# A change to a kernel

A Trainium2 kernel in raw Bass. Each change is traced through the code before it is run; then its result is given, and at the end why.

## The inputs

From the reference program:

~~~python
D_MODEL = 1024
BATCH = 1
SEQ = 256
DEPTH = 1
DEC_BATCH = 1
DEC_SEQ = 32
PAST_LEN = 256
CHUNK = 64
HEAD_DIM = 64
ATTN_SCALE = HEAD_DIM ** -0.5
A_HEADS = 4
A_WIDTH = A_HEADS * HEAD_DIM
A_PREV_CHUNKS = 8
A_REACH = A_PREV_CHUNKS * CHUNK
A_REL_CLIP = 128
B_HEADS = 8
B_KV_HEADS = 2
B_GROUP = B_HEADS // B_KV_HEADS
B_WIDTH = B_HEADS * HEAD_DIM
B_KV_WIDTH = B_KV_HEADS * HEAD_DIM
B_WINDOW = 128
B_PREV_CHUNKS = B_WINDOW // CHUNK
T5_BUCKETS = 32
T5_MAX_DISTANCE = 128
C_CH = D_MODEL // 4
CONV_W = 31
MIX_WIDTH = A_WIDTH + B_WIDTH + C_CH
IN_PROJ_WIDTH = 3 * A_WIDTH + B_WIDTH + 2 * B_KV_WIDTH + 2 * C_CH
SPLIT_POINTS = (A_WIDTH, 2 * A_WIDTH, 3 * A_WIDTH, 3 * A_WIDTH + B_WIDTH,
                3 * A_WIDTH + B_WIDTH + B_KV_WIDTH, 3 * A_WIDTH + B_WIDTH + 2 * B_KV_WIDTH)
N_EXPERTS = 32
TOP_K = 4
D_FF = D_MODEL
SWIGLU_LIMIT = 7.0
SWIGLU_ALPHA = 1.702
EXPERT_BLOCK = 128
DEEPNORM_ALPHA = (2 * DEPTH) ** 0.25
DEEPNORM_BETA = (8 * DEPTH) ** -0.25
~~~

The reference program's inputs, by name, type and shape:

~~~text
x_prompt: float32 [1, 256, 1024]
x_sample: float32 [1, 32, 1024]
cache_a_k: float32 [1, 1, 256, 4, 64]
cache_a_v: float32 [1, 1, 256, 4, 64]
cache_b_k: float32 [1, 1, 128, 2, 64]
cache_b_v: float32 [1, 1, 128, 2, 64]
state_conv: float32 [1, 1, 30, 256]
c_prompt: float32 [1, 1024]
c_sample: float32 [1, 1024]
w_in: float32 [1, 1024, 2048]
w_out: float32 [1, 1024, 1024]
rel_bias_a: float32 [1, 257, 4]
t5_bias: float32 [32, 8]
sinks: float32 [1, 8]
conv_w: float32 [1, 31, 256]
conv_b: float32 [1, 256]
conv_ln_g: float32 [1, 256]
conv_ln_b: float32 [1, 256]
w_ada: float32 [1, 1024, 6144]
b_ada: float32 [1, 6144]
ln_g: float32 [1, 2, 1024]
ln_b: float32 [1, 2, 1024]
w_router: float32 [1, 1024, 32]
b_router: float32 [1, 32]
w_e_in: float32 [1, 32, 1024, 2048]
b_e_in: float32 [1, 32, 2048]
w_e_out: float32 [1, 32, 1024, 1024]
b_e_out: float32 [1, 32, 1024]
~~~

## The kernel

This version passes the check below. Parts that the changes do not touch are left out, as marked.

~~~python
import math
from contextlib import ExitStack
import numpy as np
import concourse.bass as bass
from concourse import mybir
F32 = mybir.dt.float32
BF16 = mybir.dt.bfloat16
I32 = mybir.dt.int32
ALU = mybir.AluOpType
ACT = mybir.ActivationFunctionType
AX_X = mybir.AxisListType.X
P = 128
D = 1024
DK = D // P
SEQ, DEC, PAST = 256, 32, 256
NTOK = SEQ + DEC
TS = [128, 128, 32]
T0 = [0, 128, 256]
GROUP = [0, 0, 1]
CHUNK = 64
HD = 64
SCALE = HD ** -0.5
AH, BH = 4, 8
A_CLIP = 128
BCACHE = 128
SA_K, SB_K = PAST + DEC, BCACHE + DEC
T5_BUCKETS, T5_MAX = 32, 128
C_CH = 256
CONV_W = 31
PADW = CONV_W - 1
U_S = PADW + SEQ
U_LEN = U_S + PADW + DEC
Y_LEN = U_LEN - PADW
NE, TOPK = 32, 4
SLOTS = 64
LIMIT = 7.0
SW_ALPHA = 1.702
ALPHA = 2 ** 0.25
EPS = 1e-5
NEG = -1e30
EXT = 512
EXT_0 = 384
def t5_runs():
    rel = np.arange(EXT) - EXT_0
    nb = T5_BUCKETS // 2
    exact = nb // 2
    n = np.abs(rel)
    nf = np.maximum(n, 1).astype(np.float32)
    large = exact + (np.log(nf / exact) / math.log(T5_MAX / exact) * (nb - exact)).astype(np.int32)
    large = np.minimum(large, nb - 1)
    bucket = np.where(rel > 0, nb, 0) + np.where(n < exact, n, large)
    cuts = [0] + [j for j in range(1, EXT) if bucket[j] != bucket[j - 1]] + [EXT]
    return [(a, b, int(bucket[a])) for a, b in zip(cuts, cuts[1:])]
def hybrid_streaming_encoder_step(nc, x_prompt, x_sample, cache_a_k, cache_a_v, cache_b_k, cache_b_v, state_conv,
# ... lines 55 to 60 left out
    with ExitStack() as ctx:
        def sb(name, shape, dt=F32):
            return ctx.enter_context(nc.sbuf_tensor(name, shape, dt))
        def sem(name):
            return ctx.enter_context(nc.semaphore(name))
        W1 = [sb("w1_even", [P, DK * 2 * D]), sb("w1_odd", [P, DK * 2 * D])]
# ... lines 67 to 69 left out
        XY = sb("xy", [P, 3, D])
        HB = sb("hb", [P, 3584])
        B3 = sb("b3", [96, 3 * D], BF16)
        MT = sb("mt", [P, 4096])
        hT = MT[:, 0:2304].rearrange("p (k t) -> p k t", k=DK)
        h2row = MT[:, 2304:3328]
        modr = MT[0:34, 2304:3328].rearrange("p (s n) -> p s n", s=2)
        bada = XY[64:98, 2, :].rearrange("p (s n) -> p s n", s=2)
        va_c = MT[:, 3328:3840].rearrange("p (t c) -> p t c", t=2)
        vb_c = MT[:, 3840:3968]
        xT, glu, gsig, sg, act, aT, outb, lin = (MT[:, 512 * j:512 * (j + 1)] for j in range(8))
        hb = HB[:, 0:3072].bitcast(BF16).rearrange("p (t j d) -> p t j d", t=2, j=3)
        hb_s = HB[:, 3072:3584].bitcast(BF16)
        prob = HB[:, 0:1024].rearrange("p (s h k) -> p s h k", s=2, h=2)
        pT = HB[:, 1024:1536]
        bias_sa = HB[:, 1536:1824]
        bias_sb = HB[:, 1824:2144].rearrange("p (n k) -> p n k", n=2)
        kT_s = HB[:, 2144:2720].rearrange("p (j k) -> p j k", j=2)
        kbT_s = HB[:, 2720:2880]
        zrow = HB[:, 0:768].rearrange("p (t c) -> p t c", t=3)
        zsig = HB[:, 768:1536].rearrange("p (t c) -> p t c", t=3)
        ring = W1[1][:, 0:8192].rearrange("p (s k n) -> p s k n", s=2, k=4)
        qkT = W1[1][:, 8192:10784].rearrange("p (j t) -> p j t", j=9)
        vtok = W1[1][:, 10784:11936].rearrange("p (t c) -> p t c", t=3)
        ktok = W1[1][:, 11936:13088].rearrange("p (t c) -> p t c", t=3)
        bias_b = W1[1][:, 13088:15136].rearrange("p (h k) -> p h k", h=BH)
        bias_a = W1[1][:, 15136:16160].rearrange("p (h k) -> p h k", h=AH)
        g1b = W1[1][:, 0:2048].rearrange("p (g d) -> p g d", g=2)
        sh2b = W1[1][:, 2048:4096].rearrange("p (g d) -> p g d", g=2)
        sc2b = W1[1][:, 4096:6144].rearrange("p (g d) -> p g d", g=2)
        lng = W1[1][:, 6144:7168]
        lnb = W1[1][:, 7168:8192]
        hb_mid = W1[1][0:32, 15136:15648].bitcast(BF16)
        h2rows = [h2row, W1[1][:, 13088:14112], W1[1][:, 14112:15136]]
        cs = W2[0:64, 0:256]
        ka_c = W2[:, 256:768].rearrange("p (t c) -> p t c", t=2)
# ... lines 106 to 125 left out
        cT = sb("cT", [P, 2, DK])
        scT = sb("scT", [P, DK, 2])
        csig = sb("csig", [P, 2, DK])
        modc = sb("modc", [P, 2, 2, DK])
# ... lines 130 to 161 left out
        sel = sb("sel", [96, 2, SLOTS], BF16)
        pick = sb("pick", [P, 3, SLOTS], BF16)
        gpick = sb("gpick", [P, 3, 2 * SLOTS])
        gpickT = sb("gpickT", [P, NTOK])
        bank = [ctx.enter_context(nc.psum_tensor(f"bank{j}", [P, 512], F32)) for j in range(8)]
        ld = {n: sem(f"ld_{n}") for n in (
            "c", "x", "cs", "ka", "kb", "v", "tabs", "cb", "cln", "sinks", "be", "wr", "ext", "toep", "wout",
            "brow", "final", "x1s")}
        ld_win = [sem(f"ld_win{j}") for j in range(4)]
        ld_ada = [sem("ld_ada0"), sem("ld_ada1")]
        ld_bada = [sem("ld_bada0"), sem("ld_bada1")]
        ld_glu = [sem("ld_glu_even"), sem("ld_glu_odd")]
        ld_lin = [sem("ld_lin_even"), sem("ld_lin_odd")]
        ld_w2 = sem("ld_w2")
        st_mod = [sem("st_mod0"), sem("st_mod1")]
        st_out = sem("st_out")
        pool_chain, dve_chain, act_chain = sem("pool_chain"), sem("dve_chain"), sem("act_chain")
        consts_done, b3_done, ext_done, masks_done, cs_zero = (
            sem(n) for n in ("consts_done", "b3_done", "ext_done", "masks_done", "cs_zero"))
        csig_done, scT_done = sem("csig_done"), sem("scT_done")
        ada_done, mod_ready = sem("ada_done"), sem("mod_ready")
        tr_done, tr_used = sem("tr_done"), sem("tr_used")
        h1_ready = sem("h1_ready")
        proj_done, proj_used, gate_sig, u_ready = (sem(n) for n in ("proj_done", "proj_used", "gate_sig", "u_ready"))
        qk_copied = sem("qk_copied")
        conv_done, conv_var, conv_std, conv_z, conv_sig, conv_out = (
            sem(n) for n in ("conv_done", "conv_var", "conv_std", "conv_z", "conv_sig", "conv_out"))
        u_gated = sem("u_gated")
        kt_ready, ust_ready, ust_sent = sem("kt_ready"), sem("ust_ready"), sem("ust_sent")
        keys_ready = sem("keys_ready")
        log_done, negm_done, exp_done, prob_done = (sem(n) for n in ("log_done", "negm_done", "exp_done", "prob_done"))
        pT_done, pT_copied, o_done, o_copied = (sem(n) for n in ("pT_done", "pT_copied", "o_done", "o_copied"))
# ... lines 194 to 206 left out
        ATT = [("A", t, j) for t in range(2) for j in range(2)] + [("B", t, i) for t in range(2) for i in range(4)] \
            + [("SA", 2, 0), ("SB", 2, 0), ("SB", 2, 1)]
        NATT = len(ATT)
        PROJ = ["gg0", "ga0", "gg1", "ga1", "k0", "k1", "q0", "q1", "qb0", "qb1", "qb2", "qb3", "kb"]
        PIECE = {"g": 0, "k": 1, "q": 1, "qb": 2, "kb": 3}
        QK_AT = {"q0": 0, "q1": 1, "k0": 2, "k1": 3, "qb0": 4, "qb1": 5, "qb2": 6, "qb3": 7, "kb": 8}
        NPROJ = len(PROJ) + 3
        W_K, W_VA, W_QB, W_KB, W_VB, W_G = 256, 512, 768, 1280, 1408, 1536
        J_CS, J_KA, J_KB = 0, 1, 2
        J_M = 3
        J_H = 4
        J_Y = J_H + 6
        J_KT = J_Y + 2
        J_U = J_KT + 3
        J_Z = J_U + 1
        J_H2 = J_Z + 2
        N_OUT = 4 + 4 + 4 + 3
        def block_range(eng, i, p):
            lo = eng.value_load(cum[0:1, bass.ds(2 * i + p + 2, 1)], min_val=0, max_val=160)
            hi = eng.value_load(cum[0:1, bass.ds(2 * i + p + 3, 1)], min_val=1, max_val=160)
            return lo, hi
        def exps_through(s):
            return sum((1 if t == 2 else 2) + (kind in ("B", "SB")) for kind, t, _ in ATT[:s + 1])
        def probs_through(s):
            return sum(1 if t == 2 else 2 for _, t, _ in ATT[:s + 1])
        def logit_bank(s, h):
            return bank[(4, 2)[h] + s % 2]
        def keys_of(kind, t):
            return {"SA": SA_K, "SB": SB_K}.get(kind, P * (t + 1))
        @block.sync
        def _(sp):
            def ada_unit(u):
                pair, half = divmod(u, 2)
                if u >= 2:
                    sp.wait_ge(ada_done, u - 1)
                sp.dma_start(ring[:, u % 2], w_ada[0, 512 * half:512 * (half + 1), D * pair:D * (pair + 1)]
                             .rearrange("(k p) n -> p k n", p=P)).then_inc(ld_ada[u % 2], 16)
                if half == 0:
                    if pair >= 2:
                        sp.wait_ge(mod_ready, pair - 1)
                    for j in range(2):
                        src = b_ada[0:1, D * pair + 512 * j:D * pair + 512 * (j + 1)].to_broadcast([2, 512])
                        sp.dma_start(bada[32 * j:32 * j + 2, pair % 2, :], src).then_inc(ld_bada[pair % 2], 16)
            for u in range(4):
                ada_unit(u)
            wi = w_in[0].rearrange("(k p) n -> p k n", p=P)
            win = w1v[0]
            for piece, cols in ((0, [(W_G, 2048)]), (1, [(0, 512)]), (2, [(W_QB, W_KB)]), (3, [(W_VA, W_QB), (W_KB, W_G)])):
                for a, b in cols:
                    if piece == 2:
                        for h in range(BH):
                            to = a + HD * (2 * (h % 4) + h // 4)
                            sp.dma_start(win[:, :, to:to + HD], wi[:, :, a + HD * h:a + HD * (h + 1)]).then_inc(ld_win[piece], 16)
# ... lines 260 to 272 left out
            for j in (6, 7):
                sp.dma_start(w2v[:, j, :], wo[P * j:P * (j + 1), :]).then_inc(ld["wout"], 16)
            sp.wait_ge(ada_done, 12)
            sp.wait_ge(st_mod[0], 2 * 32)
            sp.wait_ge(st_mod[1], 2 * 32)
# ... lines 278 to 281 left out
            sp.dma_start(lnb, ln_b[0, 0:1, :].to_broadcast([P, D])).then_inc(ld["brow"], 16)
            def load_w1(par, e, half):
                src = w_e_in[0, e] if isinstance(e, int) else w_e_in[0, bass.ds(e, 1)].rearrange("a d n -> (a d) n")
                src = src.rearrange("(k p) n -> p k n", p=P)
                c = slice(D * half, D * (half + 1))
                for j in range(2):
                    sp.dma_start(w1v[par][:, 4 * j:4 * j + 4, c], src[:, 4 * j:4 * j + 4, c]).then_inc((ld_glu, ld_lin)[half][par], 16)
            def load_w2(e):
                src = w_e_out[0, e] if isinstance(e, int) else w_e_out[0, bass.ds(e, 1)].rearrange("a d n -> (a d) n")
                src = src.rearrange("(k p) n -> p k n", p=P)
                for j in range(2):
                    sp.dma_start(w2v[:, 4 * j:4 * j + 4, :], src[:, 4 * j:4 * j + 4, :]).then_inc(ld_w2, 16)
# ... lines 294 to 304 left out
            def freed(e):
                return sp.snap(sp.value_load(cum[0:1, bass.ds(e + 3, 1)], min_val=1, max_val=160) + 1,
                               min_val=2, max_val=161)
# ... lines 308 to 325 left out
            for t in range(3):
                sp.dma_start(x1_fin[0:TS[t], t, :], x1_dram[T0[t]:T0[t] + TS[t], :]).then_inc(ld["final"], 16)
            sp.dma_start(g2b[:, 0, :], mod_dram[0:1, 5 * D:6 * D].to_broadcast([P, D])).then_inc(ld["final"], 16)
            sp.dma_start(g2b[0:32, 1, :], mod_dram[1:2, 5 * D:6 * D].to_broadcast([32, D])).then_inc(ld["final"], 16)
# ... lines 330 to 337 left out
        def _(pool):
            count = [0]
            def link(ins):
                count[0] += 1
                ins.then_inc(pool_chain, 1)
                pool.wait_ge(pool_chain, count[0])
# ... lines 344 to 355 left out
            link(g.affine_select(out=a32, in_=a32, compare_op=ALU.not_equal, fill=1.0, base=-31,
                                 pattern=[[-32, 4], [1, 32]], channel_multiplier=1))
            link(g.affine_select(out=upper[:, :], in_=upper[:, :], compare_op=ALU.is_ge, fill=0.0, base=-1,
                                 pattern=[[1, P]], channel_multiplier=-1))
            for j in range(3):
                link(g.affine_select(out=eye3[:, :], in_=eye3[:, :], compare_op=ALU.not_equal, fill=1.0, base=-32 * j,
                                     pattern=[[-1, NE]], channel_multiplier=1))
            g.iota(iota[:, :], pattern=[[SLOTS, 5], [0, 2], [1, SLOTS]], base=0, channel_multiplier=0,
                   allow_small_or_imprecise_dtypes=True).then_inc(consts_done, 1)
            extA = MT[0:AH, 0:EXT]
            extB = MT[0:BH, EXT:2 * EXT]
            pool.wait_ge(ld["tabs"], 32)
            g.tensor_copy(extA[:, 0:256], tabA[:, 0:1].to_broadcast([AH, 256])).then_inc(ext_done, 1)
            g.tensor_copy(extA[:, 256:512], tabA[:, 0:256]).then_inc(ext_done, 1)
            for a, b, bk in t5_runs():
                g.tensor_copy(extB[:, a:b], tabB[:, bk:bk + 1].to_broadcast([BH, b - a])).then_inc(ext_done, 1)
            g.memset(uext[:, :, 0:PADW], 0.0).then_inc(masks_done, 1)
            pool.wait_ge(ld["be"], 32)
            for j in range(3):
                c = slice(D * j, D * (j + 1))
# ... lines 376 to 399 left out
        def _(eng):
            count = [0]
            a = nc.scalar
            def link(ins):
                count[0] += 1
                ins.then_inc(act_chain, 1)
                eng.wait_ge(act_chain, count[0])
            eng.dma_start(cT[:, 0, :], c_prompt[0].rearrange("(k p) -> p k", p=P), allow_slow_non_contiguous=True).then_inc(ld["c"], 16)
            eng.dma_start(cT[:, 1, :], c_sample[0].rearrange("(k p) -> p k", p=P), allow_slow_non_contiguous=True).then_inc(ld["c"], 16)
            eng.wait_ge(cs_zero, 1)
            eng.dma_start(cs[0:CONV_W, :], conv_w[0]).then_inc(ld["cs"], 16)
            eng.dma_start(cs[32:32 + PADW, :], state_conv[0, 0]).then_inc(ld["cs"], 16)
            eng.dma_start(tabA[:, :], rel_bias_a[0].rearrange("r h -> h r"), allow_slow_non_contiguous=True).then_inc(ld["tabs"], 16)
            eng.dma_start(tabB[:, :], t5_bias.rearrange("r h -> h r"), allow_slow_non_contiguous=True).then_inc(ld["tabs"], 16)
            eng.dma_start(ka_c, cache_a_k[0, 0].rearrange("(t p) h d -> p t (h d)", p=P)).then_inc(ld["ka"], 16)
            eng.dma_start(kb_c, cache_b_k[0, 0].rearrange("p h d -> p (h d)")).then_inc(ld["kb"], 16)
            eng.dma_start(XY[:, 0:2, :], x_prompt[0].rearrange("(t p) d -> p t d", p=P)).then_inc(ld["x"], 16)
            eng.dma_start(XY[0:32, 2, :], x_sample[0]).then_inc(ld["x"], 16)
            eng.dma_start(cbc[:, :], conv_b[0].rearrange("(k p) -> p k", p=P), allow_slow_non_contiguous=True).then_inc(ld["cb"], 16)
            eng.dma_start(clg, conv_ln_g[0:1, :].to_broadcast([P, C_CH])).then_inc(ld["cln"], 16)
            eng.dma_start(clb, conv_ln_b[0:1, :].to_broadcast([P, C_CH])).then_inc(ld["cln"], 16)
            eng.dma_start(nsink[:, :], sinks[0:1, :].to_broadcast([P, BH])).then_inc(ld["sinks"], 16)
            for i in range(4):
                for n in range(2):
                    eng.dma_start(nsink_s[32 * i:32 * i + 32, n:n + 1], sinks[0:1, 4 * n + i:4 * n + i + 1].to_broadcast([32, 1]))\
                       .then_inc(ld["sinks"], 16)
            eng.dma_start(be_src[:, 0:2 * D], b_e_in[0]).then_inc(ld["be"], 16)
            eng.dma_start(be_src[:, 2 * D:3 * D], b_e_out[0]).then_inc(ld["be"], 16)
            eng.dma_start(va_c, cache_a_v[0, 0].rearrange("(t p) h d -> p t (h d)", p=P)).then_inc(ld["v"], 16)
            eng.dma_start(vb_c, cache_b_v[0, 0].rearrange("p h d -> p (h d)")).then_inc(ld["v"], 16)
            eng.dma_start(wr[:, :, :], w_router[0].rearrange("(k p) e -> p k e", p=P)).then_inc(ld["wr"], 16)
            eng.dma_start(brb[:, :], b_router[0:1, :].to_broadcast([P, NE])).then_inc(ld["wr"], 16)
            for src, dst, n in ((cache_a_k, o_ak_s, PAST), (cache_a_v, o_av_s, PAST), (cache_b_k, o_bk_s, BCACHE), (cache_b_v, o_bv_s, BCACHE)):
                eng.dma_start(dst[0, 0, 0:n - DEC].rearrange("p h d -> p (h d)"), src[0, 0, DEC:n].rearrange("p h d -> p (h d)"))\
                   .then_inc(st_out, 16)
            eng.wait_ge(ld["c"], 32)
            a.activation(csig[:, :, :], cT[:, :, :], ACT.Sigmoid).then_inc(csig_done, 1)
            eng.wait_ge(ext_done, 2 + len(t5_runs()))
            eng.dma_start(ext_dram[0:AH, :], MT[0:AH, 0:EXT]).then_inc(ld["ext"], 16)
            eng.dma_start(ext_dram[AH:AH + BH, :], MT[0:BH, EXT:2 * EXT]).then_inc(ld["ext"], 16)
            eng.wait_ge(ld["ext"], 32)
            def toeplitz(first_row, start, rows, heads, step, keys):
                return bass.AP(tensor=ext_dram.tensor, offset=ext_dram.offset + first_row * EXT + start,
                               ap=[[1, rows], [step * EXT, heads], [1, keys]])
            eng.dma_start(bias_a, toeplitz(0, EXT_0 - 255, P, AH, 1, 256)).then_inc(ld["toep"], 16)
            eng.dma_start(bias_b, toeplitz(AH, EXT_0 - 255, P, BH, 1, 256)).then_inc(ld["toep"], 16)
            for i in range(4):
                eng.dma_start(bias_sa[32 * i:32 * i + 32, :], bass.AP(tensor=ext_dram.tensor, offset=ext_dram.offset + i * EXT + EXT_0 - PAST - 31,
                              ap=[[1, 32], [1, SA_K]])).then_inc(ld["toep"], 16)
                eng.dma_start(bias_sb[32 * i:32 * i + 32, :, :], toeplitz(AH + i, EXT_0 - BCACHE - 31, 32, 2, 4, SB_K)).then_inc(ld["toep"], 16)
            def store_mod(pair):
                eng.wait_ge(mod_ready, pair + 1)
                for j in range(2):
                    eng.dma_start(mod_dram[:, D * pair + 512 * j:D * pair + 512 * (j + 1)], modr[32 * j:32 * j + 2, pair % 2, :])\
                       .then_inc(st_mod[pair % 2], 16)
            for n, name in enumerate(PROJ + ["v0", "v1", "v2"]):
                eng.wait_ge(proj_done, n + 1)
# ... lines 457 to 473 left out
            for t in range(3):
                a.activation(zsig[0:TS[t], t, :], zrow[0:TS[t], t, :], ACT.Sigmoid).then_inc(conv_sig, 1)
            def dma_out(dst, src):
                eng.dma_start(dst, src).then_inc(st_out, 16)
# ... lines 478 to 489 left out
            def exps(s):
# ... lines 491 to 494 left out
                if s == 0:
                    eng.wait_ge(tr_used, J_Z + 2)
                if s >= 2:
                    eng.wait_ge(pT_done, s - 1)
# ... lines 499 to 524 left out
            for t in range(3):
# ... lines 526 to 528 left out
                eng.wait_ge(x1_ready, t + 1)
                eng.dma_start(x1_dram[T0[t]:T0[t] + n, :], XY[0:n, t, :]).then_inc(ld["x1s"], 16)
                for j in range(2):
                    eng.wait_ge(h2T_done, 2 * t + j + 1)
# ... lines 533 to 543 left out
            for t in range(3):
                n = TS[t]
                eng.wait_ge(top_done, t + 1)
                a.activation(gate[0:n, t, :], lg[0:n, t, :], ACT.Exp, bias=rs[0:n, t:t + 1]).then_inc(gexp_done, 1)
            for t in range(3):
                n = TS[t]
# ... lines 550 to 555 left out
            def moe(p, lo, hi):
                with eng.Fori(lo, hi) as n:
# ... lines 558 to 565 left out
                    eng.wait_ge(m["act"], n1)
                    a.activation(gsig, glu, ACT.Sigmoid, scale=SW_ALPHA).then_inc(m["sig"], 1)
                    eng.wait_ge(m["gT"], n2)
                    a.activation(gpickT[:, :], bank[5][:, 0:NTOK], ACT.Copy).then_inc(m["gT_copied"], 1)
# ... lines 570 to 584 left out
        def _(dve):
            v = nc.vector
            count = [0]
            def link(ins):
                count[0] += 1
                ins.then_inc(dve_chain, 1)
                dve.wait_ge(dve_chain, count[0])
# ... lines 592 to 596 left out
            link(v.memset(cumf[:, :], 0.0))
            dve.wait_ge(csig_done, 1)
            v.tensor_tensor(scT[:, :, :].rearrange("p k g -> p g k"), cT[:, :, :], csig[:, :, :], ALU.mult).then_inc(scT_done, 1)
            def used(j):
                dve.wait_ge(tr_done, j + 1)
                return bank[2 + j % 2]
            ps = used(J_CS)
            pv = ps[:, 0:128].rearrange("p (c w) -> p c w", c=2)
            link(v.tensor_copy(cwT[:, :, 0:CONV_W], pv[:, :, 0:CONV_W]))
            v.tensor_copy(uext[:, :, U_S:U_S + PADW], pv[:, :, 32:32 + PADW]).then_inc(tr_used, 1)
            ps = used(J_KA)
            v.tensor_copy(kT_s[:, :, 0:PAST], ps[:, :].rearrange("p (j k) -> p j k", j=2)).then_inc(tr_used, 1)
            ps = used(J_KB)
            v.tensor_copy(kbT_s[:, 0:BCACHE], ps[:, 0:BCACHE]).then_inc(tr_used, 1)
            def add_mod(pair):
                dve.wait_ge(ada_done, 2 * pair + 2)
                dve.wait_ge(ld_bada[pair % 2], 32 * (pair // 2 + 1))
                if pair >= 4:
                    dve.wait_ge(st_mod[pair % 2], 32)
                elif pair >= 2:
                    dve.wait_ge(tr_done, J_M + 1)
                one = 1.0 if pair in (1, 4) else 0.0
                for j in range(2):
                    r = slice(32 * j, 32 * j + 2)
                    ins = v.scalar_tensor_tensor(out=modr[r, pair % 2, :], in0=bank[pair % 2][r, :], scalar=one,
                                                 in1=bada[r, pair % 2, :], op0=ALU.add, op1=ALU.add)
                    if j == 0:
                        link(ins)
                ins.then_inc(mod_ready, 1)
            add_mod(0)
            add_mod(1)
            pv = used(J_M)[:, 0:272].rearrange("p (a q r) -> p a q r", a=2, q=4)
            for j in range(2):
                for g in range(2):
                    ins = v.tensor_copy(modc[:, :, g, 4 * j:4 * j + 4], pv[:, :, :, 32 * j + g])
                    if (j, g) != (1, 1):
                        link(ins)
            ins.then_inc(tr_used, 1)
            dve.wait_ge(tr_used, J_M + 1)
            dve.wait_ge(ld["ext"], 32)
            for t in range(3):
                for j in range(2):
                    ps = used(J_H + 2 * t + j)
                    for q in range(4):
                        k = 4 * j + q
                        ins = v.tensor_scalar(hT[:, k, T0[t]:T0[t] + TS[t]], ps[:, P * q:P * q + TS[t]],
                                              modc[:, 1, GROUP[t], k:k + 1], modc[:, 0, GROUP[t], k:k + 1], ALU.mult, ALU.add)
                        if q < 3:
                            link(ins)
                    ins.then_inc(tr_used, 1)
            dve.wait_ge(masks_done, 1)
            dve.wait_ge(ld["cb"], 16)
            for c in range(2):
                dve.wait_ge(proj_used, 2 * c + 2)
                link(v.tensor_tensor(uext[:, c, PADW:U_S], uext[:, c, PADW:U_S], yconv[:, c, 0:SEQ], ALU.mult))
                link(v.tensor_tensor(uext[:, c, U_S + PADW:U_LEN], uext[:, c, U_S + PADW:U_LEN], yconv[:, c, SEQ:NTOK], ALU.mult))
            dve.sem_inc(u_gated, 1)
            for c in range(2):
                link(v.tensor_scalar(yconv[:, c, :], uext[:, c, 0:Y_LEN], cwT[:, c, 0:1], cbc[:, c:c + 1], ALU.mult, ALU.add))
                for w in range(1, CONV_W):
                    link(v.scalar_tensor_tensor(out=yconv[:, c, :], in0=uext[:, c, w:w + Y_LEN], scalar=cwT[:, c, w:w + 1],
                                                in1=yconv[:, c, :], op0=ALU.mult, op1=ALU.add))
            dve.sem_inc(conv_done, 1)
            dve.wait_ge(ld["cln"], 32)
            psy = [bank[2 + J_Y % 2][:, 0:256], bank[2 + J_Y % 2][:, 256:512], bank[2 + (J_Y + 1) % 2][:, 0:256]]
            for t in range(3):
                n = TS[t]
                used(J_Y + (t == 2))
                link(v.bn_stats(bnst[0:n, 0, :], psy[t][0:n, :]))
                link(v.bn_aggr(cstat[0:n, t, :], bnst[0:n, 0, :]))
            v.tensor_scalar(cstat[:, :, 1], cstat[:, :, 1], EPS, None, ALU.add).then_inc(conv_var, 1)
            dve.wait_ge(conv_std, 1)
            link(v.reciprocal(cstd[:, :], cstd[:, :]))
            for t in range(3):
                n = TS[t]
                ins = v.tensor_scalar(zrow[0:n, t, :], psy[t][0:n, :], cstat[0:n, t, 0:1], cstd[0:n, t:t + 1],
                                      ALU.subtract, ALU.mult)
                if t == 0:
                    link(ins)
                else:
                    ins.then_inc(tr_used, 1)
                    dve.wait_ge(tr_used, J_Y + t)
            for t in range(3):
                n = TS[t]
                link(v.tensor_tensor(zrow[0:n, t, :], zrow[0:n, t, :], clg[0:n, :], ALU.mult))
                ins = v.tensor_tensor(zrow[0:n, t, :], zrow[0:n, t, :], clb[0:n, :], ALU.add)
                if t < 2:
                    link(ins)
            ins.then_inc(conv_z, 1)
            for t in range(3):
                ps = used(J_KT + t)
                v.tensor_copy(ktok[0:TS[t], t, :], ps[0:TS[t], 0:384]).then_inc(tr_used, 1)
                dve.wait_ge(tr_used, J_KT + t + 1)
                dve.sem_inc(kt_ready, 1)
            ps = used(J_U)
# ... lines 692 to 700 left out
            link(v.tensor_copy(hT[:, 6:8, 0:P], pv[:, 0]))
            v.tensor_copy(hT[:, 6:8, P:2 * P], pv[:, 1]).then_inc(tr_used, 1)
            ps = used(J_Z + 1)
            v.tensor_copy(hT[:, 6:8, SEQ:NTOK], ps[:, 0:64].rearrange("p (c n) -> p c n", c=2)).then_inc(tr_used, 1)
            link(v.tensor_copy(kT_s[:, :, PAST:SA_K], qkT[:, 2:4, SEQ:NTOK]))
            v.tensor_copy(kbT_s[:, BCACHE:SB_K], qkT[:, 8, SEQ:NTOK]).then_inc(keys_ready, 1)
# ... lines 707 to 739 left out
            def copy_o(s):
                kind, t, j = ATT[s]
                dve.wait_ge(o_done, s + 1)
                if t < 2:
                    ins = v.tensor_copy(hT[:, (0 if kind == "A" else 2) + j, T0[t]:T0[t] + P], bank[7][:, 0:P])
                elif kind == "SA":
                    ins = v.tensor_copy(hT[:, 0:2, SEQ:NTOK], bank[7][:, 0:64].rearrange("p (j q) -> p j q", j=2))
                else:
                    r = slice(64 * j, 64 * j + 64)
                    ins = v.tensor_copy(hT[r, 2:6, SEQ:NTOK], bank[7][r, 0:P].rearrange("p (i q) -> p i q", i=4))
                ins.then_inc(o_copied, 1)
# ... lines 751 to 760 left out
            def norm_rows(rows, gain, shift, t, var, std, n):
                for j in range(2):
                    link(v.bn_stats(bnst[0:n, j, :], rows[:, 512 * j:512 * (j + 1)]))
                link(v.bn_aggr(bnmv[0:n, :], bnst[0:n, :, :]))
                link(v.tensor_scalar(bnmv[0:n, 1:2], bnmv[0:n, 1:2], EPS, None, ALU.add))
                dve.sem_inc(var, 1)
                dve.wait_ge(std, t + 1)
                link(v.reciprocal(rstd[0:n, :], rstd[0:n, :]))
                link(v.tensor_scalar(rows, rows, bnmv[0:n, 0:1], rstd[0:n, :], ALU.subtract, ALU.mult))
                link(v.tensor_tensor(rows, rows, gain[0:n, :], ALU.mult))
                return v.tensor_tensor(rows, rows, shift[0:n, :], ALU.add)
            dve.wait_ge(ld["brow"], 8 * 16)
            for t in range(3):
# ... lines 774 to 784 left out
                link(v.tensor_tensor(h2row[0:n, :], rows, sc2b[0:n, g, :], ALU.mult))
                v.tensor_tensor(h2row[0:n, :], h2row[0:n, :], sh2b[0:n, g, :], ALU.add).then_inc(h2_ready, 1)
            dve.wait_ge(ld["wr"], 32)
            for t in range(3):
                n = TS[t]
                dve.wait_ge(lg_done, t + 1)
                L = lg[0:n, t, :]
# ... lines 792 to 832 left out
            def add_y(t, banks, sem_, val_):
                for h in range(2):
                    ins = v.tensor_tensor(XY[0:TS[t], t, 512 * h:512 * (h + 1)], bank[banks[h]][0:TS[t], :],
                                          XY[0:TS[t], t, 512 * h:512 * (h + 1)], ALU.add)
                return ins
            def moe(p, e, lo, hi):
# ... lines 839 to 849 left out
                with dve.Fori(lo, hi) as n:
# ... lines 851 to 878 left out
                    v.scalar_tensor_tensor(out=act[:, 0:256], in0=lin[:, 0:256], scalar=1.0, in1=gsig[:, 0:256],
                                           op0=ALU.add, op1=ALU.mult).then_inc(m["act_a"], 1)
                    dve.wait_ge(m["lin"], n2)
                    v.scalar_tensor_tensor(out=act[:, 256:512], in0=lin[:, 256:512], scalar=1.0, in1=gsig[:, 256:512],
                                           op0=ALU.add, op1=ALU.mult).then_inc(m["act"], 1)
                    dve.wait_ge(m["c2"], n2)
                    dve.wait_ge(m["y2"], n1)
# ... lines 886 to 897 left out
            for t in range(3):
                n, g = TS[t], GROUP[t]
                rows = x1_fin[0:n, t, :]
                dve.wait_ge(fin_y, t + 1)
                link(v.tensor_tensor(XY[0:n, t, :], XY[0:n, t, :], g2b[0:n, g, :], ALU.mult))
                link(v.scalar_tensor_tensor(out=rows, in0=rows, scalar=ALPHA, in1=XY[0:n, t, :], op0=ALU.mult, op1=ALU.add))
                norm_rows(rows, lng2, lnb2, t, fin_var, fin_std, n).then_inc(fin_ready, 1)
        @block.tensor
        def _(pe):
            mm = nc.tensor.matmul
            def job(j):
                if j >= 2:
                    pe.wait_ge(tr_used, j - 1)
                return bank[2 + j % 2]
            pe.wait_ge(consts_done, 2)
            pe.wait_ge(ld["cs"], 32)
            ps = job(J_CS)
            for c in range(2):
                ins = nc.tensor.transpose(ps[:, 64 * c:64 * c + 64], cs[:, P * c:P * (c + 1)], ident[0:64, 0:64])
            ins.then_inc(tr_done, 1)
            pe.wait_ge(ld["ka"], 16)
            ps = job(J_KA)
            for j in range(2):
                for t in range(2):
                    ins = nc.tensor.transpose(ps[:, PAST * j + P * t:PAST * j + P * (t + 1)], ka_c[:, t, P * j:P * (j + 1)], ident[:, :])
            ins.then_inc(tr_done, 1)
            pe.wait_ge(ld["kb"], 16)
            ps = job(J_KB)
            nc.tensor.transpose(ps[:, 0:P], kb_c, ident[:, :]).then_inc(tr_done, 1)
            def ada(u):
                pair, half = divmod(u, 2)
                pe.wait_ge(ld_ada[u % 2], 16 * (u // 2 + 1))
                if half == 0 and pair >= 2:
                    pe.wait_ge(mod_ready, pair - 1)
                for q in range(4):
                    k = 4 * half + q
                    for j in range(2):
                        ins = mm(bank[pair % 2][32 * j:32 * j + 2, :], scT[:, k, :], ring[:, u % 2, q, 512 * j:512 * (j + 1)],
                                 start=(k == 0), stop=(k == DK - 1))
                ins.then_inc(ada_done, 1)
            pe.wait_ge(scT_done, 1)
            for u in range(4):
                ada(u)
            pe.wait_ge(mod_ready, 2)
            ps = job(J_M)
            for pair in range(2):
                for q in range(4):
                    at = 34 * (4 * pair + q)
                    ins = nc.tensor.transpose(ps[:, at:at + 34], modr[:, pair, P * q:P * (q + 1)], ident[0:34, 0:34])
            ins.then_inc(tr_done, 1)
            pe.wait_ge(ld["x"], 32)
            for t in range(3):
                for j in range(2):
                    ps = job(J_H + 2 * t + j)
                    for q in range(4):
                        k = 4 * j + q
                        ins = nc.tensor.transpose(ps[:, P * q:P * q + TS[t]], XY[0:TS[t], t, P * k:P * (k + 1)], ident[0:TS[t], 0:TS[t]])
                    ins.then_inc(tr_done, 1)
            win = w1v[0]
            pe.wait_ge(tr_used, J_H + 6)
            for n, name in enumerate(PROJ + ["v0", "v1", "v2"]):
                ps = bank[4 + n % 2]
                if name in ("gg0", "k0", "qb0", "kb"):
                    piece = PIECE[name[:2] if name in ("qb0", "kb") else name[0]]
                    pe.wait_ge(ld_win[piece], (16, 16, 16 * BH, 32)[piece])
                if n >= 2:
                    pe.wait_ge(proj_used, n - 1)
# ... lines 965 to 987 left out
            for t in range(2):
                for c in range(2):
                    ins = nc.tensor.transpose(ps[:, 256 * t + P * c:256 * t + P * (c + 1)], yconv[:, c, P * t:P * (t + 1)], ident[:, :])
            ins.then_inc(tr_done, 1)
            ps = job(J_Y + 1)
            for c in range(2):
                ins = nc.tensor.transpose(ps[0:32, P * c:P * (c + 1)], yconv[:, c, U_S:U_S + DEC], ident[:, :])
            ins.then_inc(tr_done, 1)
            pe.wait_ge(proj_used, NPROJ)
            for t in range(3):
                ps = job(J_KT + t)
                for j, at in enumerate((2, 3, 8)):
                    ins = nc.tensor.transpose(ps[0:TS[t], P * j:P * (j + 1)], qkT[:, at, T0[t]:T0[t] + TS[t]], ident[:, :])
                ins.then_inc(tr_done, 1)
            ps = job(J_U)
            for g, at in enumerate((U_S - PADW, U_LEN - PADW)):
                for c in range(2):
                    ins = nc.tensor.transpose(ps[0:PADW, 256 * g + P * c:256 * g + P * (c + 1)], uext[:, c, at:at + PADW], ident[:, :])
            ins.then_inc(tr_done, 1)
            pe.wait_ge(conv_out, 3)
            ps = job(J_Z)
            for t in range(2):
                for c in range(2):
                    ins = nc.tensor.transpose(ps[:, 256 * t + P * c:256 * t + P * (c + 1)], zrow[:, t, P * c:P * (c + 1)], ident[:, :])
            ins.then_inc(tr_done, 1)
            ps = job(J_Z + 1)
            for c in range(2):
                ins = nc.tensor.transpose(ps[:, 32 * c:32 * c + 32], zrow[0:32, 2, P * c:P * (c + 1)], ident[0:32, 0:32])
            ins.then_inc(tr_done, 1)
            def logits(s):
                kind, t, j = ATT[s]
# ... lines 1019 to 1100 left out
            pe.wait_ge(o_copied, NATT)
            pe.wait_ge(tr_used, J_Z + 2)
            pe.wait_ge(mod_ready, 6)
            for t in range(2):
                for j in range(2):
# ... lines 1106 to 1144 left out
            def combine(t, banks):
                for h in range(2):
                    ins = mm(bank[banks[h]][0:TS[t], :], gpickT[64 * h:64 * h + 64, T0[t]:T0[t] + TS[t]], outb[64 * h:64 * h + 64, :],
                             start=True, stop=True)
                return ins
# ... lines 1150 to 1230 left out
_OUTS = [(1, SEQ, D), (1, DEC, D), (1, 1, 256, AH, HD), (1, 1, 256, AH, HD), (1, 1, 128, 2, HD), (1, 1, 128, 2, HD),
         (1, 1, PADW, C_CH), (1, 1, 256, AH, HD), (1, 1, 256, AH, HD), (1, 1, 128, 2, HD), (1, 1, 128, 2, HD), (1, 1, PADW, C_CH)]
def kernel(x_prompt, x_sample, cache_a_k, cache_a_v, cache_b_k, cache_b_v, state_conv, c_prompt, c_sample, w_in, w_out,
# ... lines 1234 to 1238 left out
    ins = dict(x_prompt=x_prompt, x_sample=x_sample, cache_a_k=cache_a_k, cache_a_v=cache_a_v, cache_b_k=cache_b_k,
               cache_b_v=cache_b_v, state_conv=state_conv, c_prompt=c_prompt, c_sample=c_sample, w_in=w_in, w_out=w_out,
               rel_bias_a=rel_bias_a, t5_bias=t5_bias, sinks=sinks, conv_w=conv_w, conv_b=conv_b, conv_ln_g=conv_ln_g,
               conv_ln_b=conv_ln_b, w_ada=w_ada, b_ada=b_ada, ln_g=ln_g, ln_b=ln_b, w_router=w_router, b_router=b_router,
               w_e_in=w_e_in, b_e_in=b_e_in, w_e_out=w_e_out, b_e_out=b_e_out)
    nc = _bacc.Bacc("TRN2", target_bir_lowering=False, num_devices=1, dynamic_dma_scratch_size=1024)
    arrays, args = {}, []
    for name, a in ins.items():
        a = _np.ascontiguousarray(a)
        arrays[f"in_{name}"] = a
        args.append(nc.dram_tensor(f"in_{name}", a.shape, mybir.dt.from_np(a.dtype), kind="ExternalInput").ap())
    for i, shape in enumerate(_OUTS):
        args.append(nc.dram_tensor(f"out_{i}", shape, F32, kind="ExternalOutput").ap())
    args.append(nc.dram_tensor("mod_rows", (2, 6 * D), F32, kind="Internal").ap())
    args.append(nc.dram_tensor("ext_rows", (AH + BH, EXT), F32, kind="Internal").ap())
    args.append(nc.dram_tensor("x1_rows", (NTOK, D), F32, kind="Internal").ap())
# ... lines 1255 to 1258 left out
~~~

## The check

Each version is built for the chip and then run in the instruction-level simulator with its race detector on. The run must end, and the outputs must be finite and agree with the reference within bounds. A version can fail by a data race, a semaphore race, a deadlock, NaN or inf, wrong values, a read of memory that it has not written, or a refusal by the build. The simulator fills memory that was never written with NaN and refuses most reads of bytes that still belong to an earlier tile.

## Change 1, to the kernel above

~~~diff
--- before.py
+++ after.py
@@ -88,7 +88,7 @@
         kbT_s = HB[:, 2720:2880]
         zrow = HB[:, 0:768].rearrange("p (t c) -> p t c", t=3)
         zsig = HB[:, 768:1536].rearrange("p (t c) -> p t c", t=3)
-        ring = W1[1][:, 0:8192].rearrange("p (s k n) -> p s k n", s=2, k=4)
+        ring = W1[1][:, 0:16384].rearrange("p (s k n) -> p s k n", s=4, k=4)
         qkT = W1[1][:, 8192:10784].rearrange("p (j t) -> p j t", j=9)
         vtok = W1[1][:, 10784:11936].rearrange("p (t c) -> p t c", t=3)
         ktok = W1[1][:, 11936:13088].rearrange("p (t c) -> p t c", t=3)
@@ -168,7 +168,7 @@
             "c", "x", "cs", "ka", "kb", "v", "tabs", "cb", "cln", "sinks", "be", "wr", "ext", "toep", "wout",
             "brow", "final", "x1s")}
         ld_win = [sem(f"ld_win{j}") for j in range(4)]
-        ld_ada = [sem("ld_ada0"), sem("ld_ada1")]
+        ld_ada = [sem(f"ld_ada{s}") for s in range(4)]
         ld_bada = [sem("ld_bada0"), sem("ld_bada1")]
         ld_glu = [sem("ld_glu_even"), sem("ld_glu_odd")]
         ld_lin = [sem("ld_lin_even"), sem("ld_lin_odd")]
@@ -181,7 +181,7 @@
         csig_done, scT_done = sem("csig_done"), sem("scT_done")
         ada_done, mod_ready = sem("ada_done"), sem("mod_ready")
         tr_done, tr_used = sem("tr_done"), sem("tr_used")
-        h1_ready = sem("h1_ready")
+        h1_half = sem("h1_half")
         proj_done, proj_used, gate_sig, u_ready = (sem(n) for n in ("proj_done", "proj_used", "gate_sig", "u_ready"))
         qk_copied = sem("qk_copied")
         conv_done, conv_var, conv_std, conv_z, conv_sig, conv_out = (
@@ -225,6 +225,8 @@
             lo = eng.value_load(cum[0:1, bass.ds(2 * i + p + 2, 1)], min_val=0, max_val=160)
             hi = eng.value_load(cum[0:1, bass.ds(2 * i + p + 3, 1)], min_val=1, max_val=160)
             return lo, hi
+        def ada_slot(u):
+            return u if u < 4 else u % 2
         def exps_through(s):
             return sum((1 if t == 2 else 2) + (kind in ("B", "SB")) for kind, t, _ in ATT[:s + 1])
         def probs_through(s):
@@ -237,10 +239,10 @@
         def _(sp):
             def ada_unit(u):
                 pair, half = divmod(u, 2)
-                if u >= 2:
-                    sp.wait_ge(ada_done, u - 1)
-                sp.dma_start(ring[:, u % 2], w_ada[0, 512 * half:512 * (half + 1), D * pair:D * (pair + 1)]
-                             .rearrange("(k p) n -> p k n", p=P)).then_inc(ld_ada[u % 2], 16)
+                if u >= 4:
+                    sp.wait_ge(ada_done, u - (3 if u < 6 else 1))
+                sp.dma_start(ring[:, ada_slot(u)], w_ada[0, 512 * half:512 * (half + 1), D * pair:D * (pair + 1)]
+                             .rearrange("(k p) n -> p k n", p=P)).then_inc(ld_ada[ada_slot(u)], 16)
                 if half == 0:
                     if pair >= 2:
                         sp.wait_ge(mod_ready, pair - 1)
@@ -362,8 +364,8 @@
                                      pattern=[[-1, NE]], channel_multiplier=1))
             g.iota(iota[:, :], pattern=[[SLOTS, 5], [0, 2], [1, SLOTS]], base=0, channel_multiplier=0,
                    allow_small_or_imprecise_dtypes=True).then_inc(consts_done, 1)
-            extA = MT[0:AH, 0:EXT]
-            extB = MT[0:BH, EXT:2 * EXT]
+            extA = HB[0:AH, 0:EXT]
+            extB = HB[0:BH, EXT:2 * EXT]
             pool.wait_ge(ld["tabs"], 32)
             g.tensor_copy(extA[:, 0:256], tabA[:, 0:1].to_broadcast([AH, 256])).then_inc(ext_done, 1)
             g.tensor_copy(extA[:, 256:512], tabA[:, 0:256]).then_inc(ext_done, 1)
@@ -406,6 +408,10 @@
                 eng.wait_ge(act_chain, count[0])
             eng.dma_start(cT[:, 0, :], c_prompt[0].rearrange("(k p) -> p k", p=P), allow_slow_non_contiguous=True).then_inc(ld["c"], 16)
             eng.dma_start(cT[:, 1, :], c_sample[0].rearrange("(k p) -> p k", p=P), allow_slow_non_contiguous=True).then_inc(ld["c"], 16)
+            eng.dma_start(XY[:, 0:2, :], x_prompt[0].rearrange("(t p) d -> p t d", p=P)).then_inc(ld["x"], 16)
+            eng.dma_start(XY[0:32, 2, :], x_sample[0]).then_inc(ld["x"], 16)
+            eng.wait_ge(ld["c"], 32)
+            a.activation(csig[:, :, :], cT[:, :, :], ACT.Sigmoid).then_inc(csig_done, 1)
             eng.wait_ge(cs_zero, 1)
             eng.dma_start(cs[0:CONV_W, :], conv_w[0]).then_inc(ld["cs"], 16)
             eng.dma_start(cs[32:32 + PADW, :], state_conv[0, 0]).then_inc(ld["cs"], 16)
@@ -413,8 +419,6 @@
             eng.dma_start(tabB[:, :], t5_bias.rearrange("r h -> h r"), allow_slow_non_contiguous=True).then_inc(ld["tabs"], 16)
             eng.dma_start(ka_c, cache_a_k[0, 0].rearrange("(t p) h d -> p t (h d)", p=P)).then_inc(ld["ka"], 16)
             eng.dma_start(kb_c, cache_b_k[0, 0].rearrange("p h d -> p (h d)")).then_inc(ld["kb"], 16)
-            eng.dma_start(XY[:, 0:2, :], x_prompt[0].rearrange("(t p) d -> p t d", p=P)).then_inc(ld["x"], 16)
-            eng.dma_start(XY[0:32, 2, :], x_sample[0]).then_inc(ld["x"], 16)
             eng.dma_start(cbc[:, :], conv_b[0].rearrange("(k p) -> p k", p=P), allow_slow_non_contiguous=True).then_inc(ld["cb"], 16)
             eng.dma_start(clg, conv_ln_g[0:1, :].to_broadcast([P, C_CH])).then_inc(ld["cln"], 16)
             eng.dma_start(clb, conv_ln_b[0:1, :].to_broadcast([P, C_CH])).then_inc(ld["cln"], 16)
@@ -432,15 +436,21 @@
             for src, dst, n in ((cache_a_k, o_ak_s, PAST), (cache_a_v, o_av_s, PAST), (cache_b_k, o_bk_s, BCACHE), (cache_b_v, o_bv_s, BCACHE)):
                 eng.dma_start(dst[0, 0, 0:n - DEC].rearrange("p h d -> p (h d)"), src[0, 0, DEC:n].rearrange("p h d -> p (h d)"))\
                    .then_inc(st_out, 16)
-            eng.wait_ge(ld["c"], 32)
-            a.activation(csig[:, :, :], cT[:, :, :], ACT.Sigmoid).then_inc(csig_done, 1)
             eng.wait_ge(ext_done, 2 + len(t5_runs()))
-            eng.dma_start(ext_dram[0:AH, :], MT[0:AH, 0:EXT]).then_inc(ld["ext"], 16)
-            eng.dma_start(ext_dram[AH:AH + BH, :], MT[0:BH, EXT:2 * EXT]).then_inc(ld["ext"], 16)
+            eng.dma_start(ext_dram[0:AH, :], HB[0:AH, 0:EXT]).then_inc(ld["ext"], 16)
+            eng.dma_start(ext_dram[AH:AH + BH, :], HB[0:BH, EXT:2 * EXT]).then_inc(ld["ext"], 16)
             eng.wait_ge(ld["ext"], 32)
             def toeplitz(first_row, start, rows, heads, step, keys):
                 return bass.AP(tensor=ext_dram.tensor, offset=ext_dram.offset + first_row * EXT + start,
                                ap=[[1, rows], [step * EXT, heads], [1, keys]])
+            eng.wait_ge(tr_used, J_M + 1)
+            for t in range(3):
+                eng.wait_ge(tr_done, J_H + 2 * t + 2)
+                for q in range(4):
+                    k = 4 + q
+                    ins = a.activation(hT[:, k, T0[t]:T0[t] + TS[t]], bank[3][:, P * q:P * q + TS[t]], ACT.Identity,
+                                       bias=modc[:, 0, GROUP[t], k:k + 1], scale=modc[:, 1, GROUP[t], k:k + 1])
+                ins.then_inc(h1_half, 1)
             eng.dma_start(bias_a, toeplitz(0, EXT_0 - 255, P, AH, 1, 256)).then_inc(ld["toep"], 16)
             eng.dma_start(bias_b, toeplitz(AH, EXT_0 - 255, P, BH, 1, 256)).then_inc(ld["toep"], 16)
             for i in range(4):
@@ -633,17 +643,15 @@
                         link(ins)
             ins.then_inc(tr_used, 1)
             dve.wait_ge(tr_used, J_M + 1)
-            dve.wait_ge(ld["ext"], 32)
-            for t in range(3):
-                for j in range(2):
-                    ps = used(J_H + 2 * t + j)
-                    for q in range(4):
-                        k = 4 * j + q
-                        ins = v.tensor_scalar(hT[:, k, T0[t]:T0[t] + TS[t]], ps[:, P * q:P * q + TS[t]],
-                                              modc[:, 1, GROUP[t], k:k + 1], modc[:, 0, GROUP[t], k:k + 1], ALU.mult, ALU.add)
-                        if q < 3:
-                            link(ins)
-                    ins.then_inc(tr_used, 1)
+            for t in range(3):
+                ps = used(J_H + 2 * t)
+                for k in range(4):
+                    ins = v.tensor_scalar(hT[:, k, T0[t]:T0[t] + TS[t]], ps[:, P * k:P * k + TS[t]],
+                                          modc[:, 1, GROUP[t], k:k + 1], modc[:, 0, GROUP[t], k:k + 1], ALU.mult, ALU.add)
+                ins.then_inc(tr_used, 1)
+                dve.wait_ge(h1_half, t + 1)
+                dve.wait_ge(tr_used, J_H + 2 * t + 1)
+                dve.sem_inc(tr_used, 1)
             dve.wait_ge(masks_done, 1)
             dve.wait_ge(ld["cb"], 16)
             for c in range(2):
@@ -667,6 +675,7 @@
             v.tensor_scalar(cstat[:, :, 1], cstat[:, :, 1], EPS, None, ALU.add).then_inc(conv_var, 1)
             dve.wait_ge(conv_std, 1)
             link(v.reciprocal(cstd[:, :], cstd[:, :]))
+            dve.wait_ge(ld["ext"], 32)
             for t in range(3):
                 n = TS[t]
                 ins = v.tensor_scalar(zrow[0:n, t, :], psy[t][0:n, :], cstat[0:n, t, 0:1], cstd[0:n, t:t + 1],
@@ -909,6 +918,20 @@
                 if j >= 2:
                     pe.wait_ge(tr_used, j - 1)
                 return bank[2 + j % 2]
+            def ada(u):
+                pair, half = divmod(u, 2)
+                pe.wait_ge(ld_ada[ada_slot(u)], 16 if u < 4 else 16 * (u // 2))
+                if half == 0 and pair >= 2:
+                    pe.wait_ge(mod_ready, pair - 1)
+                for q in range(4):
+                    k = 4 * half + q
+                    for j in range(2):
+                        ins = mm(bank[pair % 2][32 * j:32 * j + 2, :], scT[:, k, :], ring[:, ada_slot(u), q, 512 * j:512 * (j + 1)],
+                                 start=(k == 0), stop=(k == DK - 1))
+                ins.then_inc(ada_done, 1)
+            pe.wait_ge(scT_done, 1)
+            ada(0)
+            ada(1)
             pe.wait_ge(consts_done, 2)
             pe.wait_ge(ld["cs"], 32)
             ps = job(J_CS)
@@ -924,20 +947,8 @@
             pe.wait_ge(ld["kb"], 16)
             ps = job(J_KB)
             nc.tensor.transpose(ps[:, 0:P], kb_c, ident[:, :]).then_inc(tr_done, 1)
-            def ada(u):
-                pair, half = divmod(u, 2)
-                pe.wait_ge(ld_ada[u % 2], 16 * (u // 2 + 1))
-                if half == 0 and pair >= 2:
-                    pe.wait_ge(mod_ready, pair - 1)
-                for q in range(4):
-                    k = 4 * half + q
-                    for j in range(2):
-                        ins = mm(bank[pair % 2][32 * j:32 * j + 2, :], scT[:, k, :], ring[:, u % 2, q, 512 * j:512 * (j + 1)],
-                                 start=(k == 0), stop=(k == DK - 1))
-                ins.then_inc(ada_done, 1)
-            pe.wait_ge(scT_done, 1)
-            for u in range(4):
-                ada(u)
+            ada(2)
+            ada(3)
             pe.wait_ge(mod_ready, 2)
             ps = job(J_M)
             for pair in range(2):
~~~

### Trace

1. Hunks in order.
 - `ring`: now `W1[1][:, 0:16384]`, `s=4`, so four slots of 4096 columns.
 - `ld_ada`: four semaphores. `h1_ready` is renamed `h1_half`.
 - `ada_slot(u)`: u for u<4, else u%2. SP `ada_unit`: waits only from u=4, with a new threshold.
 - Pool `extA`/`extB`: moved from MT to HB columns 0:1024. The ACT stores of them follow.
 - ACT: the XY loads and the `csig` activation come earlier. The odd half of `hT` (k=4..7) is now made on ACT from `bank[3]`, before the toeplitz loads.
 - DVE: makes only k=0..3, without `link`, and adds `dve.sem_inc(tr_used, 1)`. The `ld["ext"]` wait moves down to before `zrow`.
 - PE: `ada` is defined earlier; units 0 and 1 run before J_CS, units 2 and 3 after J_KB.

2. Ring bounds. `w1_odd` has DK*2*D = 16384 columns, so slot 3 is 12288:16384 and ends exactly at the tensor's end. No space is added.

3. Slot reuse on SP. u=0..3 fill slots 0..3 with no wait; these are first uses. u=4 (slot 0) waits `ada_done` ≥ 4-3 = 1, which unit 0 gives; u=5 waits ≥ 2, which unit 1 gives. u=6 (slot 0, last reader unit 4) waits ≥ 5; u=7 waits ≥ 6; u=11 waits ≥ 10, its slot last read by unit 9. Each threshold is exactly the reader's.

4. Load counts on PE. Units 0..3 wait 16 each on their own semaphore. u=4 waits 16*(4//2) = 32, and slot 0 has received loads 0 and 4: 32. u=5: 32. u=6: 48 from loads 0, 4, 6. u=10: 80 from loads 0, 4, 6, 8, 10. Could a later load's partial increments fill an earlier wait? Load 4 is issued only after `ada_done` 1, and unit 0 had by then passed its wait for 16; load 6 similarly follows unit 4. The full counts are unambiguous.

5. Do slots 2 and 3 collide with `qkT`, `vtok`, `ktok`, `bias_b`, `bias_a` (8192:16160)? Unit 2 reads 8192:12288 and unit 3 reads 12288:16384. The toeplitz loads write 13088:16160. Formerly nothing but `ext` held them; now `eng.wait_ge(tr_used, J_M + 1)` = 4 precedes them. The fourth `tr_used` comes from the DVE copy after the J_M transposes, which PE issues after `pe.wait_ge(mod_ready, 2)`; the second `mod_ready` follows `ada_done` ≥ 4 in `add_mod(1)`. So the toeplitz writes follow both the loads and the reads of slots 2 and 3. The projection outputs come after `pe.wait_ge(tr_used, J_H + 6)`, later still.

6. ext in HB. Pool writes rows 0:8, columns 0:1024; ACT waits `ext_done` for all copies before storing. HB neighbours written early: `kT_s` at 2144, `kbT_s` at 2720, `bias_sa` at 1536, `bias_sb` at 1824. None overlaps. `zrow` (0:768) on DVE is the first printed writer that overlaps, and `dve.wait_ge(ld["ext"], 32)` now stands before it. `zsig` (768:1536) is written by ACT, which itself passed `ld["ext"]` ≥ 32. `prob` and `pT` come after `zrow`'s transposes. The location of `be_src` is in left-out lines and stays open. MT 0:1024 no longer holds ext, so removing DVE's early wait loses nothing for `hT`.

7. Early XY loads. `bada` sits at partitions 64:98 of `XY[:, 2]`; the x load writes 0:32 there. They are disjoint. `csig` needs only `cT`, and its `ld["c"]` wait moved with it. Does `scT` still get its data? Yes, through `csig_done`.

8. Deadlock question at the start. PE's first wait is `scT_done`; DVE gives it after `csig_done`; ACT gives that after the two c loads, now ahead of `cs_zero`. Then PE runs units 0 and 1, J_CS, J_KA, J_KB, whose loads ACT issues without waiting on PE. DVE consumes those three jobs, then `add_mod(0)` (`ada_done` 2) and `add_mod(1)` (`ada_done` 4). Units 2 and 3 are pair 1, so `pair >= 2` asks no `mod_ready`. ACT meanwhile waits `ext_done` on Pool, whose printed waits are `tabs` and later `be`; both loads are issued before ACT's `ext_done` wait. No cycle appears in the printed lines.

9. Banks of the h1 jobs. J_H = 4, so job 4+2t is in `bank[2]` and job 5+2t in `bank[3]`, matching ACT's `bank[3]`. t=0: ACT waits `tr_done` ≥ 6, that is jobs 0..5 done. t=1: ≥ 8; t=2: ≥ 10. PE job 7, the next writer of bank 3, waits `tr_used` ≥ 6. DVE's own copy gives 5; the sixth is the `sem_inc`, issued after `h1_half` ≥ 1 and after `tr_used` ≥ 5. So job 7 follows ACT's reads. Job 6 (bank 2) waits ≥ 5, DVE's reads. DVE on bank 2 and ACT on bank 3 run in different banks, so no collision between them. The last trip: `tr_used` reaches 10 = J_H+6, the value PE's projection waits for; J_Y = 10 follows with `tr_used` ≥ 9. Counts agree with the constants.

10. Could the sequencer-only `sem_inc` run ahead of DVE's copy? The increment sits behind `dve.wait_ge(tr_used, J_H + 2 * t + 1)`: 5, 7, 9, each of which needs the data instruction's own completion. That closes it.

11. The unlinked groups. Four `tensor_scalar`s on DVE and four activations on ACT signal only on the last. They write disjoint columns of `hT` (k*288) and read only PSUM and `modc`; none reads another's output, so the stale same-engine read that the Trainium skill warns of on the VectorE page does not arise. The remaining question is whether the fourth's completion covers the first three. The skill's PSUM page calls the ScalarE and VectorE queues strict FIFO and has engine-attached updates fire at completion; it does not spell out that one completion covers earlier ones. In the passing code `add_y` issues two tensor_tensors and returns only the second, unlinked, though its caller is left out. This is the thinnest point.

12. Operands on ACT. `func(scale * in + bias)` with `[128,1]` pointers for both is what ScalarE takes; input is PSUM fp32, output SBUF fp32. Scale comes from `modc[:, 1]` (which carries the added 1.0 of pair 1) and bias from `modc[:, 0]`, the same as the DVE form. `modc` is finished before ACT reads it: three copies are linked, the fourth gives `tr_used` 4. Values agree.

13. `h1_ready` has no printed user, and PE gates the projection on `tr_used`. Moved `ada` is defined before every printed call; later units (in left-out lines) use the same function.

14. Weighing. Every new reuse meets a wait: slots through `ada_done`, the bias areas through `tr_used` ≥ 4, HB through `ld["ext"]`, bank 3 through `h1_half` and the `sem_inc`. The riskiest new access is the load of slots 2 and 3 over the bias area, closed by `eng.wait_ge(tr_used, J_M + 1)`; the residual doubt is the single signal for four unlinked writes. The forecast is that the version should pass.

Verdict before the run: it passes the check (chance of passing: 80 in 100).

### Result

The version passed the check. It also gave the right result on a Trainium2 chip.

## Why change 1 passed

A near version failed with a semaphore race:

~~~text
SemaphoreRace: DVE (I-887) increments semaphore 149:tr_used from 5 to 6 and is not ordered after PE (I-2010)'s wait for it >= 5, which can be met by DVE (I-885) (incremented it to 5) and also by this update: on hardware the wait may pass after either.
~~~

From that version to this one:

~~~diff
--- before.py
+++ after.py
@@ -365,6 +365,6 @@
             g.iota(iota[:, :], pattern=[[SLOTS, 5], [0, 2], [1, SLOTS]], base=0, channel_multiplier=0,
                    allow_small_or_imprecise_dtypes=True).then_inc(consts_done, 1)
-            extA = MT[0:AH, 0:EXT]
-            extB = MT[0:BH, EXT:2 * EXT]
+            extA = HB[0:AH, 0:EXT]
+            extB = HB[0:BH, EXT:2 * EXT]
             pool.wait_ge(ld["tabs"], 32)
             g.tensor_copy(extA[:, 0:256], tabA[:, 0:1].to_broadcast([AH, 256])).then_inc(ext_done, 1)
@@ -438,6 +438,6 @@
                    .then_inc(st_out, 16)
             eng.wait_ge(ext_done, 2 + len(t5_runs()))
-            eng.dma_start(ext_dram[0:AH, :], MT[0:AH, 0:EXT]).then_inc(ld["ext"], 16)
-            eng.dma_start(ext_dram[AH:AH + BH, :], MT[0:BH, EXT:2 * EXT]).then_inc(ld["ext"], 16)
+            eng.dma_start(ext_dram[0:AH, :], HB[0:AH, 0:EXT]).then_inc(ld["ext"], 16)
+            eng.dma_start(ext_dram[AH:AH + BH, :], HB[0:BH, EXT:2 * EXT]).then_inc(ld["ext"], 16)
             eng.wait_ge(ld["ext"], 32)
             def toeplitz(first_row, start, rows, heads, step, keys):
@@ -644,5 +644,4 @@
             ins.then_inc(tr_used, 1)
             dve.wait_ge(tr_used, J_M + 1)
-            dve.wait_ge(ld["ext"], 32)
             for t in range(3):
                 ps = used(J_H + 2 * t)
@@ -652,4 +651,5 @@
                 ins.then_inc(tr_used, 1)
                 dve.wait_ge(h1_half, t + 1)
+                dve.wait_ge(tr_used, J_H + 2 * t + 1)
                 dve.sem_inc(tr_used, 1)
             dve.wait_ge(masks_done, 1)
@@ -676,4 +676,5 @@
             dve.wait_ge(conv_std, 1)
             link(v.reciprocal(cstd[:, :], cstd[:, :]))
+            dve.wait_ge(ld["ext"], 32)
             for t in range(3):
                 n = TS[t]
~~~

The new split makes one counter stand for the reads of two engines, with both increments made on DVE's queue: DVE's fourth `tensor_scalar` raises `tr_used` (to 5 for t=0), then `dve.sem_inc(tr_used, 1)` stands for ACT's half (to 6). PE's `job` waits `tr_used` ≥ 5 before it rewrites `bank[2]`, so that count must mean DVE's own reads are over.

The line that keeps it so is `dve.wait_ge(tr_used, J_H + 2 * t + 1)`: 5, 7, 9. The bare increment then cannot land before the data instruction's.

The near version lacks that line. Its message names exactly this: I-887 takes `tr_used` from 5 to 6 and could itself meet PE's wait for 5, which I-885 is meant to meet. `h1_half` orders only ACT's reads of `bank[3]`; it says nothing of DVE's copy. The PSUM page supports the hazard: sequencer instructions wait for prior ones to be dispatched, not completed. On a chip PE could then likely overwrite `bank[2]` while DVE reads it (not run).

The other differing lines move the ext rows from MT to HB and the `ld["ext"]` wait to before `zrow`; the message does not concern them. The passing version also gave the right result on a chip.

The trace in hindsight. Step 10 decided it: it asked whether the bare `sem_inc` could run ahead of the copy and closed it with the added wait, the fault the near version shows. Step 9 counts 5, 6 and 10 correctly. Step 14 named the slot 2 and 3 loads as riskiest; that access is closed by `tr_used` ≥ 4, but the near run failed at step 10's place. Step 11's doubt, one signal for four unlinked writes, raised no complaint in the simulator, and the chip run was right. Step 6 left `be_src` open and step 13 rested on left-out calls of `ada`; the pass showed no fault in either.

To carry over. When one consumer's work is split over two engines, one of them raises the counting semaphore for both, and the engine that refills the bank waits for the count in between, check that a bare `sem_inc` on the sequencer comes behind a wait for the preceding data instruction's own increment or an explicit drain, or is ordered after the refilling engine's wait for that increment.
